# A change to a kernel

A Trainium2 kernel in Tile. Each change is traced through the code before it is run; then its result is given, and at the end why.

## The reference

~~~python
import jax, jax.numpy as jnp
from jax import lax
import numpy as np
D_MODEL = 2048
BATCH = 1
SEQ = 512
DEPTH = 1
D_RWKV = D_MODEL // 2
D_POOL = D_MODEL - D_RWKV
HEAD_SIZE = 64
N_HEADS = D_RWKV // HEAD_SIZE
DECAY_LORA = 64
ICLR_LORA = 64
VRES_LORA = 32
POOL_WINDOWS = (2, 4, 8, 16)
N_POOL_GROUPS = len(POOL_WINDOWS)
POOL_GROUP_DIM = D_POOL // N_POOL_GROUPS
D_PLE = 256
N_SHIFT = 3 * D_RWKV + DECAY_LORA + ICLR_LORA
N_IN = N_SHIFT + D_RWKV + 2 * D_POOL
RMS_EPS = 1e-6
GN_EPS = 64e-5
KK_EPS = 1e-12
kernel_name = "hybrid_rwkv7_multiscale_pool_trunk"
def rms_norm(x, g):
    xf = x.astype(jnp.float32)
    y = xf * lax.rsqrt(jnp.mean(xf * xf, axis=-1, keepdims=True) + RMS_EPS)
    return (y * g.astype(jnp.float32)).astype(x.dtype)
def token_shift(s):
    return jnp.pad(s, ((0, 0), (1, 0), (0, 0)))[:, :-1]
def wkv7_scan(r, w, k, v, kk, a):
    B, T, H, N = r.shape
    def step(S, inp):
        r_t, w_t, k_t, v_t, kk_t, a_t = inp
        sa = jnp.einsum('bhvk,bhk->bhv', S, -kk_t)
        S = (S * w_t[:, :, None, :]
             + sa[..., None] * (kk_t * a_t)[:, :, None, :]
             + v_t[..., None] * k_t[:, :, None, :])
        y_t = jnp.einsum('bhvk,bhk->bhv', S, r_t)
        return S, y_t
    xs = tuple(jnp.moveaxis(t, 1, 0) for t in (r, w, k, v, kk, a))
    S0 = jnp.zeros((B, H, N, N), jnp.float32)
    _, ys = lax.scan(step, S0, xs)
    return jnp.moveaxis(ys, 0, 1)
def head_group_norm(y, w, b):
    B, T, H, N = y.shape
    mean = jnp.mean(y, axis=-1, keepdims=True)
    var = jnp.mean(jnp.square(y - mean), axis=-1, keepdims=True)
    yn = (y - mean) * lax.rsqrt(var + GN_EPS)
    return yn.reshape(B, T, H * N) * w.astype(jnp.float32) + b.astype(jnp.float32)
def causal_multiscale_pool(u):
    B, T, _ = u.shape
    ug = u.astype(jnp.float32).reshape(B, T, N_POOL_GROUPS, POOL_GROUP_DIM)
    c = jnp.cumsum(ug, axis=1)
    pos = jnp.arange(1, T + 1, dtype=jnp.float32)
    means = []
    for g, win in enumerate(POOL_WINDOWS):
        cg = c[:, :, g]
        prev = jnp.pad(cg, ((0, 0), (win, 0), (0, 0)))[:, :T]
        cnt = jnp.minimum(pos, jnp.float32(win))
        means.append((cg - prev) / cnt[None, :, None])
    mean = jnp.stack(means, axis=2)
    return mean - ug
def setup_inputs(seed: int = 0) -> dict:
    key = jax.random.key(seed)
    ks = jax.random.split(key, 24)
    f32 = jnp.float32
    nrm = lambda k, s, sc: jax.random.normal(k, s, f32) * sc
    L = DEPTH
    return {
        "x": nrm(ks[0], (BATCH, SEQ, D_MODEL), 1.0),
        "p": nrm(ks[1], (DEPTH, BATCH, SEQ, D_PLE), 1.0),
        "norm_g": 1.0 + nrm(ks[2], (L, D_MODEL), 0.02),
        "w_in": nrm(ks[3], (L, D_MODEL, N_IN), D_MODEL ** -0.5),
        "mu": jax.random.uniform(ks[4], (L, N_SHIFT), f32),
        "w0": jax.random.uniform(ks[5], (L, D_RWKV), f32, minval=-6.0, maxval=1.0),
        "w_up": nrm(ks[6], (L, DECAY_LORA, D_RWKV), 0.1 * DECAY_LORA ** -0.5),
        "a0": nrm(ks[7], (L, D_RWKV), 0.1),
        "a_up": nrm(ks[8], (L, ICLR_LORA, D_RWKV), 0.1 * ICLR_LORA ** -0.5),
        "v0": nrm(ks[9], (L - 1, D_RWKV), 0.1),
        "v_down": nrm(ks[10], (L - 1, D_RWKV, VRES_LORA), D_RWKV ** -0.5),
        "v_up": nrm(ks[11], (L - 1, VRES_LORA, D_RWKV), 0.5 * VRES_LORA ** -0.5),
        "k_k": 0.85 + nrm(ks[12], (L, D_RWKV), 0.02),
        "k_a": 1.0 + nrm(ks[13], (L, D_RWKV), 0.02),
        "r_k": nrm(ks[14], (L, N_HEADS, HEAD_SIZE), 0.1),
        "ln_w": 1.0 + nrm(ks[15], (L, D_RWKV), 0.02),
        "ln_b": nrm(ks[16], (L, D_RWKV), 0.01),
        "w_pool": nrm(ks[17], (L, N_POOL_GROUPS, POOL_GROUP_DIM, POOL_GROUP_DIM), POOL_GROUP_DIM ** -0.5),
        "pool_scale": 0.5 + nrm(ks[18], (L, D_POOL), 0.05),
        "w_out": nrm(ks[19], (L, D_MODEL, D_MODEL), D_MODEL ** -0.5),
        "w_ple": nrm(ks[20], (L, D_PLE, D_MODEL), D_PLE ** -0.5),
        "w_pg": nrm(ks[21], (L, D_MODEL, D_MODEL), D_MODEL ** -0.5),
        "b_pg": nrm(ks[22], (L, D_MODEL), 0.01),
        "final_g": 1.0 + nrm(ks[23], (D_MODEL,), 0.02),
    }
def reference(x, p, norm_g, w_in, mu, w0, w_up, a0, a_up, v0, v_down, v_up, k_k, k_a, r_k,
              ln_w, ln_b, w_pool, pool_scale, w_out, w_ple, w_pg, b_pg, final_g):
    B, T, _ = x.shape
    dt = x.dtype
    f32 = jnp.float32
    v_first = None
    o1 = D_RWKV
    o2 = 2 * D_RWKV
    o3 = 3 * D_RWKV
    o4 = o3 + DECAY_LORA
    for i in range(DEPTH):
        h = rms_norm(x, norm_g[i])
        z = jnp.einsum('btd,dn->btn', h, w_in[i])
        zs = z[..., :N_SHIFT]
        g_rwkv = z[..., N_SHIFT:N_SHIFT + D_RWKV]
        u = z[..., N_SHIFT + D_RWKV:N_SHIFT + D_RWKV + D_POOL]
        g_pool = z[..., N_SHIFT + D_RWKV + D_POOL:]
        zs = zs + (token_shift(zs) - zs) * mu[i]
        r = zs[..., :o1]
        k = zs[..., o1:o2]
        v = zs[..., o2:o3]
        wd = zs[..., o3:o4]
        ad = zs[..., o4:]
        w_loglog = -jax.nn.softplus(-(w0[i] + jnp.tanh(wd) @ w_up[i])) - 0.5
        decay = jnp.exp(-jnp.exp(w_loglog.astype(f32)))
        a = jax.nn.sigmoid(a0[i] + ad @ a_up[i])
        if i == 0:
            v_first = v
        else:
            nu = jax.nn.sigmoid(v0[i - 1] + (v @ v_down[i - 1]) @ v_up[i - 1])
            v = v + (v_first - v) * nu
        kk = (k * k_k[i]).astype(f32).reshape(B, T, N_HEADS, HEAD_SIZE)
        kk = kk / jnp.maximum(jnp.linalg.norm(kk, axis=-1, keepdims=True), KK_EPS)
        k = k * (1.0 + (a - 1.0) * k_a[i])
        rh = r.astype(f32).reshape(B, T, N_HEADS, HEAD_SIZE)
        kh = k.astype(f32).reshape(B, T, N_HEADS, HEAD_SIZE)
        vh = v.astype(f32).reshape(B, T, N_HEADS, HEAD_SIZE)
        ah = a.astype(f32).reshape(B, T, N_HEADS, HEAD_SIZE)
        wh = decay.reshape(B, T, N_HEADS, HEAD_SIZE)
        y = wkv7_scan(rh, wh, kh, vh, kk, ah)
        y = head_group_norm(y, ln_w[i], ln_b[i])
        bonus = jnp.sum(rh * kh * r_k[i].astype(f32), axis=-1, keepdims=True) * vh
        y_rwkv = (y + bonus.reshape(B, T, D_RWKV)).astype(dt) * jax.nn.silu(g_rwkv)
        d = causal_multiscale_pool(u).astype(dt)
        y_pool = jnp.einsum('btgc,gcd->btgd', d, w_pool[i]).reshape(B, T, D_POOL)
        y_pool = y_pool * pool_scale[i] * jax.nn.silu(g_pool)
        y_mix = jnp.concatenate([y_rwkv, y_pool], axis=-1)
        x = x + jnp.einsum('btc,cd->btd', y_mix, w_out[i])
        gate = jax.nn.sigmoid(jnp.einsum('btd,de->bte', x, w_pg[i]) + b_pg[i])
        x = x + gate * jnp.einsum('btq,qd->btd', p[i], w_ple[i])
    return rms_norm(x, final_g)
_drawn_inputs = setup_inputs
def setup_inputs(seed=0):
    import zlib
    import numpy as np
    out = dict(_drawn_inputs(seed))
    spreads = {}
    factors = {'norm_g': 3.573,
     'w_up': 52.104,
     'a0': 3.607,
     'a_up': 3.809,
     'k_k': 200.0,
     'k_a': 7.509,
     'ln_w': 64.0,
     'ln_b': 200.0,
     'pool_scale': 21.985,
     'b_pg': 200.0,
     'final_g': 23.773,
     'p': 8.0,
     'w_ple': 8.0,
     'w_pg': 8.0}
    for name, (base, spread) in spreads.items():
        noise = np.random.default_rng([zlib.crc32(name.encode()), seed]).standard_normal(out[name].shape)
        drawn = base * np.exp(spread * noise) if base else spread * noise
        out[name] = __import__('jax').numpy.asarray(drawn.astype(out[name].dtype))
    for name, factor in factors.items():
        out[name] = (out[name] * factor).astype(out[name].dtype)
    return out
~~~

## The kernel

This version passes the check below. Parts that the changes do not touch are left out, as marked.

~~~python
import math
from contextlib import ExitStack
import concourse.bass as bass
import concourse.tile as tile
from concourse import mybir
from concourse.masks import make_identity
from concourse._compat import with_exitstack
F32 = mybir.dt.float32
F32R = mybir.dt.float32r
I32 = mybir.dt.int32
AF = mybir.ActivationFunctionType
ALU = mybir.AluOpType
P = 128
T = 512
D = 2048
KT = D // P
NT = T // P
DR = 1024
NJ = DR // P
LORA = 64
C = 64
NCH = T // C
DPLE = 256
WINDOWS = (2, 4, 8, 16)
O_R, O_K, O_V, O_L, O_G = 0, DR, 2 * DR, 3 * DR, 3 * DR + 128
O_U, O_GP = O_G + DR, O_G + 2 * DR
KAPPA = math.exp(-0.5)
CK = 4
@with_exitstack
def trunk_kernel(ctx: ExitStack, tc: tile.TileContext, x, p, norm_g, w_in, mu, w0, w_up, a0, a_up,
                 k_k, k_a, r_k, ln_w, ln_b, w_pool, pool_scale, w_out, w_ple, w_pg, b_pg, final_g, out):
    nc = tc.nc
    PSUM = bass.MemoryType.PSUM
    x, p, w_in, w_out, w_ple, w_pg = x[0], p[0, 0], w_in[0], w_out[0], w_ple[0], w_pg[0]
    out = out[0]
    cst = ctx.enter_context(tc.tile_pool(name="cst", bufs=1))
    dram = ctx.enter_context(tc.tile_pool(name="dram", bufs=2, space=bass.MemoryType.DRAM))
    wp = ctx.enter_context(tc.tile_pool(name="wp", bufs=4))
    hp = ctx.enter_context(tc.tile_pool(name="hp", bufs=1))
    s2 = ctx.enter_context(ExitStack())
    psA = s2.enter_context(tc.tile_pool(name="psA", bufs=2, space=PSUM))
    psM = s2.enter_context(tc.tile_pool(name="psM", bufs=3, space=PSUM))
    sx = ctx.enter_context(ExitStack())
    xp = sx.enter_context(tc.tile_pool(name="xp", bufs=4))
    psX = sx.enter_context(tc.tile_pool(name="psX", bufs=3, space=PSUM))
    xs = []
    def load_x(tt, parts):
        xt = xp.tile([P, D], F32, name=f"xt{tt}", tag="xt")
        w_ = D // parts
        for i in range(parts):
            nc.sync.dma_start(out=xt[:, i * w_:(i + 1) * w_], in_=x[tt * P:(tt + 1) * P, i * w_:(i + 1) * w_])
        xs.append(xt)
    load_x(0, 4)
    ngr = xp.tile([KT, P], F32, name="ngr", bufs=1)
    nc.sync.dma_start(out=ngr, in_=norm_g[0].rearrange("(r c) -> r c", c=P))
    load_x(1, 4)
    epsr = cst.tile([P, 1], F32, name="epsr")
    nc.gpsimd.memset(epsr, 1e-6)
    warm = cst.tile([P, 1], F32, name="warm")
    nc.scalar.activation(warm, epsr, AF.Sqrt)
    ident = cst.tile([P, P], F32, name="ident")
    make_identity(nc, ident)
    def keep_if(ap, pattern, cmp, base, mult, fill=0.0):
        nc.gpsimd.affine_select(out=ap, in_=ap, pattern=pattern, compare_op=cmp, fill=fill,
                                base=base, channel_multiplier=mult)
    blkf = xp.tile([P, P], F32, name="blkf", bufs=1)
# ... lines 67 to 69 left out
    blk = cst.tile([P, P], F32R, name="blk")
    nc.vector.tensor_copy(blk, blkf)
    seg = cst.tile([P, T], F32, name="seg")
    nc.gpsimd.memset(seg, 1.0)
    nc.gpsimd.memset(seg.rearrange("p (c t) -> p c t", t=C)[:, :, 0:1], 0.0)
    msk = cst.tile([P, 3, C], F32, name="msk")
# ... lines 76 to 80 left out
    i32 = cst.tile([P, 8, 32], F32, name="i32")
# ... lines 82 to 88 left out
    col, nr = {}, 0
    for n_, _, r_ in names:
        col[n_] = nr
        nr += r_
    prow = xp.tile([nr, P], F32, name="prow", bufs=1)
    prm = cst.tile([P, nr], F32, name="prm")
    ngc = cst.tile([P, KT], F32, name="ngc")
    dprm = cst.tile([P, 25 + 9 * 8], F32, name="dprm")
    def pc(n_, i):
        return prm[:, col[n_] + i:col[n_] + i + 1]
    def dp(o, i):
        return dprm[:, o + i:o + i + 1]
    hhi = hp.tile([P, KT, T], F32R, name="hhi", tag="ahi")
    hlo = hp.tile([P, KT, T], F32R, name="hlo", tag="alo")
    def wsplit(src, kt, n, nm):
        raw = wp.tile([P, kt, n], F32, name=f"raw_{nm}", tag="raw")
        nc.sync.dma_start(out=raw, in_=src)
        hi = wp.tile([P, kt, n], F32R, name=f"whi_{nm}", tag="whi")
        lo = wp.tile([P, kt, n], F32R, name=f"wlo_{nm}", tag="wlo")
        nc.scalar.copy(hi, raw)
        nc.vector.tensor_tensor(lo, raw, hi.bitcast(F32), ALU.subtract)
        return hi, lo
    def split(hi, lo, src):
        c_ = nc.scalar.copy(hi, src)
        nc.vector.tensor_tensor(lo, src, hi.bitcast(F32), ALU.subtract)
        return c_
    def rsqrt(y, v, t):
        nc.vector.tensor_scalar(y.bitcast(I32), v.bitcast(I32), -0.5, float(0x5F3759DF), ALU.mult, ALU.add)
        nc.vector.tensor_scalar(v, v, -0.5, None, ALU.mult)
        for _ in range(3):
            if v.shape[-1] * v.shape[1] == 1:
                nc.vector.scalar_tensor_tensor(t, y, v, y, ALU.mult, ALU.mult)
            else:
                nc.vector.tensor_tensor(t, y, v, ALU.mult)
                nc.vector.tensor_tensor(t, t, y, ALU.mult)
            nc.vector.scalar_tensor_tensor(y, t, 1.5, y, ALU.add, ALU.mult)
    pin = [False]
    def mm(*a, **k):
        i = nc.tensor.matmul(*a, **k)
        return tc.keep_in_program_order(i) if pin[0] else i
    def tr(*a):
        i = nc.tensor.transpose(*a)
        return tc.keep_in_program_order(i) if pin[0] else i
    def mm3(ps, wh, wl, xh, xl, first, last):
        mm(ps, wh, xh, start=first, stop=False)
        mm(ps, wh, xl, start=False, stop=False)
        return mm(ps, wl, xh, start=False, stop=last)
    plan, ready = [], {}
    def plan_cols(c0, nm):
        for c in range(KT // CK):
            plan.append((nm, c, w_in[c * CK * P:(c + 1) * CK * P, c0:c0 + P].rearrange("(k p) n -> p k n", p=P), CK, P))
    def chunk(nm, c, ahead=2):
        while (nm, c) not in ready or ahead > 0:
            if (nm, c) in ready:
                ahead -= 1
            if not plan:
                break
            n_, c_, src, kt, w_ = plan.pop(0)
            if (n_, c_) not in ready:
                ready[n_, c_] = wsplit(src, kt, w_, f"{n_}_{c_}")
        return ready.pop((nm, c))
    yd = dram.tile([KT, P, T], F32, name="yd", bufs=1)
    LORD = (2, "l", "l", "l", "l", 3)
# ... lines 152 to 154 left out
    EC = 512
# ... lines 156 to 164 left out
    pled = dram.tile([T, D], F32, name="pled", bufs=1)
# ... lines 166 to 185 left out
    def load_l():
        n_, c_, src, kt, w_ = plan.pop(0)
        raw = wp.tile([P, kt, w_], F32, name=f"raw_{n_}_{c_}", tag="raw")
        nc.sync.dma_start(out=raw, in_=src)
        lraw.append(raw)
# ... lines 191 to 195 left out
    for n_, src, r_ in names:
        flat = src[0].rearrange("h n -> (h n)") if n_ == "r_k" else src[0]
        nc.sync.dma_start(out=prow[col[n_]:col[n_] + r_, :], in_=flat.rearrange("(r c) -> r c", c=P))
    WPOS, SPOS = (5, 7, 9, 11), (5, 10)
    def stats(tt, parts=2):
        w_ = D // parts
        ss = xp.tile([P, parts], F32, name=f"ss{tt}", tag="ss")
        for i in range(parts):
            cs = slice(i * w_, (i + 1) * w_)
            junk = xp.tile([P, w_], F32, name=f"junk{tt}_{i}", tag=f"junk{i % 2}", bufs=2)
# ... lines 206 to 210 left out
        rs = xp.tile([P, 1], F32, name=f"rs{tt}", tag="rs")
# ... lines 212 to 221 left out
    pt = psM.tile([P, T], F32, name="pt_prm", tag="m")
# ... lines 223 to 225 left out
    zl = psA.tile([P, T], F32, name="zl", tag="acc")
    def half(hf):
        return slice(256 * hf, 256 * hf + 256)
    def xt_half(hf, d):
        hc = half(hf)
        pt = (psM, psX)[d % 2].tile([P, T], F32, name=f"pt_h{hf}_{d}", tag="mx"[d % 2])
        for i in range(2):
            src = xs[2 * hf + i][:, d * P:(d + 1) * P]
            nc.tensor.transpose(pt[:, i * P:(i + 1) * P], src, ident)
        nc.scalar.activation(hhi[:, d, hc], pt[:, 0:256], AF.Copy, scale=ngc[:, d:d + 1])
        nc.vector.scalar_tensor_tensor(hlo[:, d, hc], pt[:, 0:256], ngc[:, d:d + 1], hhi[:, d, hc].bitcast(F32),
                                       ALU.mult, ALU.subtract)
    def z_half(hf, d):
        hc = half(hf)
        wh, wl = wl_[d // CK]
        mm3(zl[:, hc], wh[:, d % CK, :], wl[:, d % CK, :], hhi[:, d, hc], hlo[:, d, hc], d == 0, d == KT - 1)
    wl_ = []
    for d in range(KT):
        xt_half(0, d)
        if d in WPOS:
            c = len(wl_)
            wh = wp.tile([P, CK, P], F32R, name=f"whi_l_{c}", tag="whi")
            wl = wp.tile([P, CK, P], F32R, name=f"wlo_l_{c}", tag="wlo")
# ... lines 249 to 257 left out
    pt = psM.tile([P, T], F32, name="pt_prm", tag="m")
# ... lines 259 to 262 left out
    for g, win in enumerate(WINDOWS):
        t_ = cst.tile([P, win], F32, name=f"rc{g}")
# ... lines 265 to 267 left out
    def derived(o, n_, cnt, m_, a_):
        nc.vector.tensor_scalar(dprm[:, o:o + cnt], prm[:, col[n_]:col[n_] + cnt], m_, a_, ALU.mult, ALU.add)
# ... lines 270 to 280 left out
    pp = spp.enter_context(tc.tile_pool(name="pp", bufs=2))
    s2a = ctx.enter_context(ExitStack())
    rw = s2a.enter_context(tc.tile_pool(name="rw", bufs=1))
    psS = s2a.enter_context(tc.tile_pool(name="psS", bufs=1, space=PSUM))
    psY = s2a.enter_context(tc.tile_pool(name="psY", bufs=2, space=PSUM))
    pin[0] = True
    wab = {}
    def load_ab(j):
        jc = slice(j * P, (j + 1) * P)
        w2 = []
        for nm, src in (("u", w_up), ("a", a_up)):
            raw = rw.tile([P, P], F32, name=f"{nm}r{j}", tag=f"l{nm}r")
            for h in range(2):
                nc.scalar.dma_start(out=raw[64 * h:64 * h + 64, :], in_=src[0, :, jc])
            w2.append((raw, rw.tile([P, P], F32R, name=f"{nm}s{j}", tag=f"l{nm}s")))
        wab[j] = w2
    load_ab(0)
    sbd = [rw.tile([P, P], F32, name=f"sbd{i}") for i in range(2)]
    zsp = [rw.tile([P, P], F32, name=f"zs{i}") for i in range(2)]
    uaz = [rw.tile([P, P], F32R, name=f"uaz{i}") for i in range(2)]
# ... lines 301 to 304 left out
    def shifted(ps, dst, mi):
        nc.scalar.activation(dst, ps, AF.Copy, scale=dp(0, mi))
        nc.vector.scalar_tensor_tensor(dst[:, 1:T], ps[:, 0:T - 1], pc("mu", mi), dst[:, 1:T], ALU.mult, ALU.add)
    def silu2(ps, dst):
        nc.scalar.activation(dst, ps, AF.Tanh, scale=0.5)
        nc.vector.scalar_tensor_tensor(dst, dst, 1.0, ps, ALU.add, ALU.mult)
    la = rw.tile([P, T], F32, name="la", tag="t", bufs=4)
    shifted(zl, la, 24)
    nc.scalar.activation(la[0:64, :], la[0:64, :], AF.Tanh)
    lal = rw.tile([P, T], F32R, name="lal")
    hh = []
    for nm, rows in (("u", slice(0, 64)), ("a", slice(64, 128))):
        dup = rw.tile([P, T], F32, name=f"dup_{nm}", tag="t", bufs=4)
        for h in range(2):
            nc.scalar.dma_start(out=dup[64 * h:64 * h + 64, :], in_=la[rows, :])
        t_ = rw.tile([P, T], F32R, name=f"{nm}hh")
# ... lines 321 to 326 left out
    def zcols(ps, nm):
        for c in range(KT // CK):
            wh, wl = chunk(nm, c)
            for k in range(CK):
                kk = c * CK + k
                mm3(ps, wh[:, k, :], wl[:, k, :], hhi[:, kk, :], hlo[:, kk, :], kk == 0, kk == KT - 1)
                place[0] = 3 * (kk + 1)
                yield 3
    def pool_unit(n):
        g, i = n // 4, n % 2
        win = WINDOWS[g]
        ps = psA.tile([P, T], F32, name=f"zb{n}", tag="acc")
        yield from zcols(ps, f"b{n}")
        if n % 4 < 2:
            u_ = pp.tile([P, T], F32, name=f"u{n}", tag="u")
# ... lines 342 to 344 left out
            while w_ < win:
                n_ = pp.tile([P, T], F32, name=f"sw{n}_{w_}", tag="sw")
# ... lines 347 to 351 left out
            if i == 0:
                dhl[g] = (pp.tile([P, 2, T], F32R, name=f"dh{g}", tag="dh", bufs=1),
                          pp.tile([P, 2, T], F32R, name=f"dl{g}", tag="dl", bufs=1))
            dh, dl = dhl[g]
            split(dh[:, i, :], dl[:, i, :], u_)
            return
        dh, dl = dhl[g]
        sgp = pp.tile([P, T], F32, name=f"sgp{n}", tag="sgp", bufs=1)
        silu2(ps, sgp)
        pq = psM.tile([P, T], F32, name=f"pp{n}", tag="m")
# ... lines 362 to 365 left out
        m = 2 * g + i
        nc.vector.scalar_tensor_tensor(sgp, pq, dp(73, m), sgp, ALU.mult, ALU.mult)
        nc.scalar.dma_start(out=yd[NJ + m], in_=sgp)
    phl, pn = [], []
    def embed_unit(ec):
        ws = [chunk(f"e{ec}_{k}", 0) for k in range(2)]
        for tt in range(NT):
            ts_ = slice(tt * P, (tt + 1) * P)
            pq = (psA, psM)[tt % 2].tile([P, EC], F32, name=f"pple{ec}_{tt}", tag=("acc", "m")[tt % 2])
# ... lines 375 to 382 left out
            t_ = pp.tile([P, EC], F32, name=f"ple{ec}_{tt}", tag=("u", "sw")[tt % 2])
            nc.scalar.copy(t_, pq)
            nc.scalar.dma_start(out=pled[ts_, ec * EC:(ec + 1) * EC], in_=t_)
            yield 3
    def stream():
        for kind, nm, j in jobs:
# ... lines 389 to 394 left out
            if kind == "p":
                for k in range(2):
                    pt = psM.tile([P, T], F32, name=f"ppt{k}", tag="m")
                    for tt in range(NT):
                        tr(pt[:, tt * P:(tt + 1) * P], pn[0][:, tt, k * P:(k + 1) * P], ident)
                    a_ = rw.tile([P, T], F32R, name=f"phi{k}", tag=("sk", "sr")[k], bufs=2)
                    b_ = rw.tile([P, T], F32R, name=f"plo{k}", tag=("sv", "sg")[k], bufs=2)
                    split(a_, b_, pt)
                    phl.append((a_, b_))
                yield 3
                continue
            ps = psA.tile([P, T], F32, name=f"z{nm}{j}", tag="acc")
            yield from zcols(ps, f"{nm}{j}")
            t_ = rw.tile([P, T], F32, name=f"s{nm}{j}", tag=f"s{nm}", bufs=2)
# ... lines 409 to 415 left out
    def pump(n):
        debt[0] += n
        while debt[0] > 0:
            c = next(big, None)
            if c is None:
                debt[0] = 0
                return
            debt[0] -= c
    def pump_to(n):
        debt[0] += n
        unit, half = sum(HC), HC[2]
        off = (place[0] + debt[0]) % unit
        debt[0] += min((-off, half - off, unit - off), key=abs)
        pump(0)
    def need(nm, j):
        while (nm, j) not in zt:
            if next(big, None) is None:
                assert (nm, j) in zt
        return zt[nm, j]
    pws, kks, late = {}, {}, [None]
    H1, H2, H3, H4, H5, HE = 6, 12, 20, 8, 13, 40
    def decay_and_rate(j):
        (ur, us), (ar_, as_) = wab.pop(j)
        for raw, st, z_, lo, hi in ((ur, us, uaz[0], slice(64, 128), slice(0, 64)),
                                    (ar_, as_, uaz[1], slice(0, 64), slice(64, 128))):
            nc.scalar.copy(st, raw)
            nc.scalar.copy(z_[hi, :], raw[hi, :])
            nc.vector.tensor_tensor(st[lo, :], raw[lo, :], st[lo, :].bitcast(F32), ALU.subtract)
        ps = psM.tile([P, T], F32, name=f"pu{j}", tag="m")
        mm(ps, us, uhh, start=True, stop=False)
        mm(ps, uaz[0], lal, start=False, stop=True)
        sig = rw.tile([P, T], F32, name=f"sig{j}", tag="t", bufs=4)
        nc.scalar.activation(sig, ps, AF.Tanh, scale=0.5, bias=dp(81, j))
        nc.vector.tensor_scalar(sig, sig, 0.5, 0.5, ALU.mult, ALU.add)
        nc.vector.tensor_tensor_scan(sig, seg, sig, 0.0, ALU.mult, ALU.add)
        pw = rw.tile([P, NCH, C + 1], F32, name=f"pw{j}", tag="pw", bufs=2)
        ipw = rw.tile([P, NCH, C], F32, name=f"ipw{j}", tag="ipw")
        nc.gpsimd.memset(pw[:, :, 0:1], 1.0)
        sig3 = sig.rearrange("p (c t) -> p c t", t=C)
        nc.scalar.activation(pw[:, :, 1:C + 1], sig3, AF.Exp, scale=-KAPPA)
        nc.scalar.activation(ipw, sig3, AF.Exp, scale=KAPPA)
        ps = psM.tile([P, T], F32, name=f"pa{j}", tag="m")
        mm(ps, as_, ahh, start=True, stop=False)
        mm(ps, uaz[1], lal, start=False, stop=True)
        tha = rw.tile([P, T], F32, name=f"tha{j}", tag="tha")
        nc.scalar.activation(tha, ps, AF.Tanh, scale=0.5, bias=dp(25, j))
        pws[j] = (pw, ipw, tha)
    st_ = {}
    def prepare_key(j):
        k_ = need("k", j)
        kk = rw.tile([P, T], F32, name=f"kk{j}", tag="kk")
        nc.scalar.activation(kk, k_, AF.Square, scale=pc("k_k", j))
        kqh = rw.tile([P, T], F32R, name=f"kqh{j}", tag="t", bufs=4)
        kql = rw.tile([P, T], F32R, name=f"kql{j}", tag="t", bufs=4)
        split(kqh, kql, kk)
        kks[j] = (kk, kqh, kql)
    def norm_key(j):
        kk, kqh, kql = kks[j]
        ps = psM.tile([P, T], F32, name=f"pss{j}", tag="m")
        mm(ps, blk, kqh, start=True, stop=False)
        mm(ps, blk, kql, start=False, stop=True)
        late[0] = nc.vector.tensor_scalar(kk, ps, 1e-24, None, ALU.max)
    def scale_key(j):
        k_, kk = need("k", j), kks[j][0]
        nc.vector.reciprocal(kk, kk)
        nc.vector.scalar_tensor_tensor(kk, k_, pc("k_k", j), kk, ALU.mult, ALU.mult)
        kks[j] = kk
    def prepare(j):
        k_, r_, v_ = need("k", j), need("r", j), need("v", j)
        pw, ipw, tha = pws.pop(j)
        kk = kks.pop(j)
        if j + 1 < NJ:
            load_ab(j + 1)
        ar = rw.tile([P, NCH // 2, 4, C], F32, name=f"ar{j}", tag="ar", bufs=2)
        bk = rw.tile([P, NCH // 2, 4, C], F32, name=f"bk{j}", tag="bk")
        k4 = kk.rearrange("p (q c t) -> p q c t", c=2, t=C)
        pw4 = pw.rearrange("p (q c) t -> p q c t", c=2)
        i4 = ipw.rearrange("p (q c) t -> p q c t", c=2)
        kp = rw.tile([P, T], F32, name=f"kp{j}", tag="kp")
        nc.vector.tensor_scalar(kp, tha, dp(33, j), dp(41, j), ALU.mult, ALU.add)
        nc.vector.tensor_tensor(kp, kp, k_, ALU.mult)
        nc.vector.tensor_scalar(tha, tha, 0.5, 0.5, ALU.mult, ALU.add)
        nc.vector.tensor_tensor(ar[:, :, 0::3, :], r_.rearrange("p (q c t) -> p q c t", c=2, t=C),
                                pw4[:, :, :, 1:C + 1], ALU.mult)
        nc.vector.tensor_tensor(bk[:, :, 0::3, :], kp.rearrange("p (q c t) -> p q c t", c=2, t=C), i4, ALU.mult)
        nc.vector.scalar_tensor_tensor(ar[:, :, 1:3, :], k_.rearrange("p (q c t) -> p q c t", c=2, t=C), dp(89, j),
                                       pw4[:, :, :, 0:C], ALU.mult, ALU.mult)
        nc.vector.tensor_tensor(kk, kk, tha, ALU.mult)
        nc.vector.tensor_tensor(bk[:, :, 1:3, :], k4, i4, ALU.mult)
        nc.vector.scalar_tensor_tensor(kp, r_, dp(49, j), kp, ALU.mult, ALU.mult)
        kph = rw.tile([P, T], F32R, name=f"kph{j}", tag="t", bufs=4)
        kpl = rw.tile([P, T], F32R, name=f"kpl{j}", tag="t", bufs=4)
        split(kph, kpl, kp)
        bkd = dram.tile([P, NCH * P], F32, name=f"bkd{j}", tag="bkd")
        nc.sync.dma_start(out=bkd, in_=bk.rearrange("p q s c -> p (q s c)"))
        st_[j] = dict(pw=pw, ar=ar, bk=bk, bkd=bkd, v_=v_, kp=(kph, kpl))
    bkn = rw.tile([P, NCH, P], F32, name="bkn")
    def turn_key(j, hf):
        cs = slice(4 * hf, 4 * hf + 4)
        nc.vector.transpose(bkn[:, cs, :].rearrange("p c (b k) -> p (c b) k", k=32),
                            st_[j]["bg"][:, cs, :, :].rearrange("p c b k -> p (c b) k"))
    def scores(j):
        ar, bk, v_ = (st_[j][n_] for n_ in ("ar", "bk", "v_"))
        kph, kpl = st_[j].pop("kp")
        mt = rw.tile([P, 2, 8, 2, C], F32, name=f"mt{j}", tag="mt", bufs=2)
        pm = [[psM.tile([P, T], F32, name=f"pm{j}_{par}0", tag="m"),
               psY.tile([P, T], F32, name=f"pm{j}_{par}1", tag="y")] for par in range(2)]
        for par in range(2):
            for q in range(4):
                for h in range(2):
                    rows = slice(64 * h, 64 * h + 64)
                    mm(pm[par][h][:, q * P:(q + 1) * P], bk[rows, q, 2 * par:2 * par + 2, :],
                       ar[rows, q, 2 * par:2 * par + 2, :], start=True, stop=True)
        for par in range(2):
            for h in range(2):
                nc.vector.tensor_tensor(mt[:, par, h::2, :, :],
                                        pm[par][h].rearrange("p (u a t) -> p u a t", u=4, a=2),
                                        msk[:, par:par + 2, :].unsqueeze(1).to_broadcast([P, 4, 2, C]), ALU.mult)
        ps = psM.tile([P, T], F32, name=f"pbo{j}", tag="m")
        mm(ps, blk, kph, start=True, stop=False)
        mm(ps, blk, kpl, start=False, stop=True)
        bv = rw.tile([P, T], F32, name=f"bv{j}", tag="bv", bufs=2)
        nc.vector.tensor_tensor(bv, ps, v_, ALU.mult)
        nd = dram.tile([2, 2, 8, 32, 32], F32, name=f"nd{j}", tag="nd")
        for par in range(2):
            pb = 64 * (1 - par)
            for b in range(2):
                rows = slice(pb + 32 * b, pb + 32 * b + 32)
                nc.sync.dma_start(out=nd[par, b].rearrange("u r c -> r u c"),
                                  in_=mt[rows, par, :, 1 - par, 32 * b:32 * b + 32])
        nb = []
        for i in range(2):
            t_ = rw.tile([P, 16, 32], F32, name=f"n32{j}_{i}", tag=("kk", "kp")[i])
            n_ = nc.sync.dma_start(out=t_, in_=nd[:, :, :, 16 * i:16 * i + 16, :].rearrange(
                "a b u r c -> (a b u) r c").unsqueeze(0).to_broadcast([4, 32, 16, 32]))
            nb.append(t_)
        bg = rw.tile([P, NCH, 4, 32], F32, name=f"bg{j}", tag="bk")
        with tc.issue_after(n_.ins):
            for q in range(4):
                nc.sync.dma_start(out=bg[32 * q:32 * q + 32],
                                  in_=st_[j]["bkd"].rearrange("(b k) (c q i) -> q k c b i", b=4, q=4, i=32)[q])
        st_[j].update(mt=mt, nb=nb, bv=bv, bg=bg)
    def invert(j):
        nb = st_[j].pop("nb")
        xw = rw.tile([P, 8, 32], F32, name=f"xw{j}", tag="xw")
        tm = rw.tile([P, 8, 32], F32, name=f"tm{j}", tag="tm")
        for s in range(31):
            n_, w_ = s // 4 + 1, 31 - s
            xin = i32 if s == 0 else xw
            nc.vector.tensor_tensor(tm[:, 0:n_, 0:w_], xin[:, 0:n_, s:s + 1].to_broadcast([P, n_, w_]),
                                    nb[s // 16][:, s % 16:s % 16 + 1, s + 1:32].to_broadcast([P, n_, w_]), ALU.mult)
            if s == 0:
                nc.gpsimd.tensor_copy(xw, i32)
            nc.vector.tensor_tensor(xw[:, 0:n_, s + 1:32], xw[:, 0:n_, s + 1:32], tm[:, 0:n_, 0:w_], ALU.add)
            yield
        xd = dram.tile([2, 2, 8, 8, 4, 32], F32, name=f"xd{j}", tag="xd")
        for q in range(4):
            nc.sync.dma_start(out=xd[:, :, :, :, q, :].rearrange("a b u i c -> (a b u) i c"),
                              in_=xw[32 * q:32 * q + 32])
        x1 = rw.tile([P, 8, C], F32, name=f"x1{j}", tag="x1", bufs=2)
        nc.gpsimd.memset(x1, 0.0)
        for par in range(2):
            pb = 64 * (1 - par)
            for b in range(2):
                nc.sync.dma_start(out=x1[pb + 32 * b:pb + 32 * b + 32, :, 32 * b:32 * b + 32],
                                  in_=xd[par, b].rearrange("u i q c -> (i q) u c"))
        st_[j]["x1"] = x1
    def gather(j):
        d = st_[j]
        v_, mt = d.pop("v_"), d["mt"]
        if j + 1 < NJ:
            prepare_key(j + 1)
            decay_and_rate(j + 1)
        uv = rw.tile([P, NCH, P], F32, name=f"uv{j}", tag="uv")
        ps = psY.tile([P, T], F32, name=f"pv{j}", tag="y")
        for tt in range(NT):
            tr(ps[:, tt * P:(tt + 1) * P], v_[:, tt * P:(tt + 1) * P], ident)
        pv = ps.rearrange("p (t c) -> p t c", c=P)
        nc.scalar.copy(uv[0:64, 0::2, :], pv[0:64])
        nc.scalar.copy(uv[64:128, 1::2, :], pv[64:128])
        if j == 0:
            turn_key(0, 0)
            turn_key(0, 1)
        pump(H4)
        d.update(uv=uv)
        if j + 1 < NJ:
            norm_key(j + 1)
        pump(H5)
        pump(HX)
        x1 = d["x1"]
        def units(fn):
            for u in range(8):
                for par in range(2):
                    fn(u, par, 64 * (1 - par))
        y1 = rw.tile([P, 8, 32], F32, name=f"y1{j}", tag="tm")
        with tc.issue_after(late[0].ins):
            yt = [nc.vector.transpose(y1[pb:pb + 32], x1[pb:pb + 32, :, 0:32]) for pb in (0, 64)]
        if j + 1 < NJ:
            with tc.issue_after(yt[0].ins), tc.issue_after(yt[1].ins):
                scale_key(j + 1)
        ps3 = psM.tile([P, 8, 32], F32, name=f"pq2{j}", tag="m")
        units(lambda u, par, pb: mm(ps3[pb + 32:pb + 64, u, :],
                                                  mt[pb:pb + 32, par, u, 1 - par, 32:64],
                                                  y1[pb:pb + 32, u, :], start=True, stop=True,
                                                  tile_position=(pb, pb + 32)))
        q2t = rw.tile([P, 8, 32], F32, name=f"q2{j}", tag="xw")
        with tc.high_priority(offset=HP):
            for pb in (0, 64):
                nc.scalar.copy(q2t[pb + 32:pb + 64], ps3[pb + 32:pb + 64])
        psv = psM.tile([P, 8, C], F32, name=f"pmv{j}", tag="m")
        units(lambda u, par, pb: mm(psv[pb:pb + 64, u, :], mt[64 - pb:128 - pb, par, u, 1 - par, :],
                                    uv[64 - pb:128 - pb, 2 * (u // 2) + par, 64 * (u % 2):64 * (u % 2) + 64],
                                    start=True, stop=True))
        ps4 = psM.tile([P, 8, 32], F32, name=f"px2{j}", tag="m")
        units(lambda u, par, pb: mm(ps4[pb:pb + 32, u, :], q2t[pb + 32:pb + 64, u, :],
                                                  x1[pb + 32:pb + 64, u, 32:64], start=True, stop=True,
                                                  tile_position=(pb + 32, pb)))
        for pb in (0, 64):
            nc.scalar.copy(x1[pb:pb + 32, :, 32:64], ps4[pb:pb + 32])
        mv = rw.tile([P, 4, P], F32, name=f"mv{j}", tag="mv")
        nc.scalar.copy(zsp[0][64:128, :].rearrange("p (h t) -> p h t", h=2), psv[64:128, 0:2, :])
        nc.scalar.copy(mv.rearrange("p q (h t) -> p (q h) t", h=2), psv)
        d["mv"] = mv
        pump(H1)
        if pending:
            pending.pop()()
        pump(H1)
    def recur(j, work, between):
        d = st_.pop(j)
        pw, ar, mt, bv, uv, mv, x1 = (d[n_] for n_ in ("pw", "ar", "mt", "bv", "uv", "mv", "x1"))
        hop = [0]
        HC1, HC2, HC3 = HC
        lead = [None]
        def step():
            hop[0] += 1
            if hop[0] > HS:
                with tc.issue_after(lead[0].ins):
                    for _ in range(HN):
                        next(work, None)
        ysb = rw.tile([P, NT, P], F32, name=f"ysb{j}", tag="t", bufs=4)
        pys = {}
        for ch in range(NCH):
            par, q = ch % 2, ch // 2
            pb = 64 * (1 - par)
            cur, nxt = sbd[ch % 2], sbd[(ch + 1) % 2]
            pcc = pw[:, ch, C:C + 1]
            sl = slice((ch % 4) * P, (ch % 4 + 1) * P)
            if ch % 4 == 0:
                pys[ch // 4] = psY.tile([P, T], F32, name=f"py{j}_{ch}", tag="y")
            py = pys[ch // 4]
            zs = zsp[par]
            if ch > 0:
                mm(py[:, sl], ar[:, q, 2 * par:2 * par + 2, :], cur, start=ch in (1, 4), stop=True,
                                 skip_group_check=True)
                with tc.high_priority(offset=HP):
                    lead[0] = nc.vector.tensor_tensor(zs[pb:pb + 64], py[pb:pb + 64, sl], mv[pb:pb + 64, q, :],
                                                      ALU.add)
                step()
                pump(HC1)
            if ch == NCH - 1 and j + 1 < NJ:
                with tc.issue_after(lead[0].ins):
                    turn_key(j + 1, 0)
                    turn_key(j + 1, 1)
            psu = psS.tile([P, T], F32, name=f"pu{j}_{ch}", tag="s")
            mm(psu[:, 0:P], x1[:, 2 * q:2 * q + 2, :], zs, start=True, stop=True)
            for h in range(2):
                hc = slice(64 * h, 64 * h + 64)
                with tc.high_priority(offset=HP):
                    nc.scalar.copy(uv[pb:pb + 64, ch, hc], psu[hc, hc])
            step()
            pump(HC2)
            if ch < NCH - 1:
                pss = psS.tile([P, T], F32, name=f"ps{j}_{ch}", tag="s")
                mm(pss[:, 0:P], bkn[:, ch, :], uv[:, ch, :], start=True, stop=True)
                for h in range(2):
                    hc = slice(64 * h, 64 * h + 64)
                    with tc.high_priority(offset=HP):
                        if ch == 0:
                            lead[0] = nc.vector.tensor_scalar(nxt[hc, hc], pss[hc, hc], pcc[hc], None, ALU.mult)
                        else:
                            lead[0] = nc.vector.scalar_tensor_tensor(nxt[hc, hc], pss[hc, hc], pcc[hc], s0p[hc, :],
                                                                     ALU.mult, ALU.add)
                s0p = rw.tile([P, C], F32, name=f"s0p{j}_{ch}", tag="s0p", bufs=2)
                pcn = pw[:, ch + 1, C:C + 1]
                if ch < NCH - 2:
                    for h in range(2):
                        hc = slice(64 * h, 64 * h + 64)
                        nc.gpsimd.tensor_scalar(s0p[hc, :], nxt[hc, hc], pcn[hc], None, ALU.mult)
            if ch == NCH - 1:
                for c0 in range(0, NCH, 4):
# ... lines 706 to 715 left out
                    for pr in range(2):
                        yr = slice(64 * pr, 64 * pr + 64)
                        nc.scalar.copy(ysb[yr, c0 // 2:c0 // 2 + 2, :], py4[yr, pr::2, :])
            step()
            if ch == 0:
# ... lines 721 to 725 left out
        st = rw.tile([P, 8, 6], F32, name=f"st{j}", tag="st")
        mvr = rw.tile([P, 8, 2], F32, name=f"mvr{j}", tag="mvr")
        y8 = ysb.rearrange("p q (h c) -> p (q h) c", h=2)
        for i in range(8):
            nc.vector.bn_stats(st[:, i, :], y8[:, i, :])
        for i in range(8):
            nc.vector.bn_aggr(mvr[:, i, :], st[:, i, :])
        rs8 = rw.tile([P, 8, 1], F32, name=f"rs8{j}", tag="rs8")
        ve8 = rw.tile([P, 8, 1], F32, name=f"ve8{j}", tag="ve8")
        nc.vector.tensor_scalar(ve8, mvr[:, :, 1:2], 64e-5, None, ALU.add)
        nt8 = rw.tile([P, 8, 1], F32, name=f"nt8{j}", tag="nt8")
        rsqrt(rs8, ve8, nt8)
        for i in range(8):
            nc.vector.tensor_scalar(y8[:, i, :], y8[:, i, :], mvr[:, i, 0:1], rs8[:, i, :],
                                    ALU.subtract, ALU.mult)
        def finish():
            sg = need("g", j)
            ps = psM.tile([P, T], F32, name=f"pyt{j}", tag="m")
            for tt in range(NT):
                tr(ps[:, tt * P:(tt + 1) * P], ysb[:, tt, :], ident)
            yo = rw.tile([P, T], F32, name=f"yo{j}", tag="t", bufs=4)
            nc.scalar.activation(yo, ps, AF.Identity, scale=dp(57, j), bias=dp(65, j))
            nc.vector.tensor_tensor(yo, yo, bv, ALU.add)
            nc.vector.tensor_tensor(yo, yo, sg, ALU.mult)
            nc.scalar.dma_start(out=yd[j], in_=yo)
        pending.append(finish)
    HC, HT, HX = (6, 9, 9), 130, 13
    HS, HN = 5, 2
    HP = 1000
    pending = []
    need("k", 0)
    need("r", 0)
    prepare_key(0)
    decay_and_rate(0)
    norm_key(0)
    scale_key(0)
# ... lines 762 to 769 left out
    for j in range(NJ):
        def between():
            pump(H3 if j + 1 < NJ else HC[2])
            if j + 1 < NJ:
                scores(j + 1)
                pump_to(H2)
        if j + 1 == NJ:
            pn.append(rw.tile([P, NT, DPLE], F32, name="pn", tag="ar", bufs=2))
            for h in range(2):
                nc.scalar.dma_start(out=pn[0][:, 2 * h:2 * h + 2, :],
                                    in_=p[256 * h:256 * h + 256, :].rearrange("(t p) q -> p t q", p=P))
        if j + 1 < NJ:
            prepare(j + 1)
        recur(j, invert(j + 1) if j + 1 < NJ else iter(()), between)
        if j + 1 < NJ:
            gather(j + 1)
    pump(HE)
    pending.pop()()
    s2a.close()
    psB = ctx.enter_context(tc.tile_pool(name="psB", bufs=3, space=PSUM))
    lp = ctx.enter_context(tc.tile_pool(name="lp", bufs=1))
    sy = ctx.enter_context(ExitStack())
    ymp = sy.enter_context(tc.tile_pool(name="ymp", bufs=1))
    yhi = ymp.tile([P, KT, T], F32R, name="yhi")
    ylo = ymp.tile([P, KT, T], F32R, name="ylo")
    AHEAD = 6
    def load_y(k):
        t_ = ymp.tile([P, T], F32, name=f"yin{k}", tag="yin", bufs=AHEAD)
        nc.scalar.dma_start(out=t_, in_=yd[k])
        split(yhi[:, k, :], ylo[:, k, :], t_)
    for k in order[:AHEAD]:
# ... lines 801 to 803 left out
    x2hi = hp.tile([P, KT, T], F32R, name="x2hi", tag="ahi")
    x2lo = hp.tile([P, KT, T], F32R, name="x2lo", tag="alo")
    x2d = dram.tile([T, D], F32, name="x2d", bufs=1)
    KEEP, LATE = 8, 4
    TP = 40
    nacc = [0]
    def acc_tile(nm):
        nacc[0] += 1
        pool, tag = (psB, "accb") if nacc[0] % 5 in (1, 2, 3) else (psA, "acc")
        return pool.tile([P, EC], F32, name=nm, tag=tag)
    def proj(w, hi_, lo_, ec, nm, ks=range(KT), tts=range(NT), keep=None, aside=None):
        acc = {tt: acc_tile(f"acc_{nm}{ec}_{tt}") for tt in tts}
        for i, k in enumerate(ks):
# ... lines 817 to 819 left out
            if (f"{nm}{ec}_{k}", 0) in ready:
                wh, wl = ready.pop((f"{nm}{ec}_{k}", 0))
            elif nm == "o" and ec == 0 and i < 4:
                wh, wl = chunk(f"{nm}{ec}_{k}", 0)
            elif keep is None or LATE <= i < KT - KEEP:
                wh, wl = wsplit(src, 1, EC, f"{nm}{ec}_{k}")
            else:
                raw = wp.tile([P, 1, EC], F32, name=f"raw_{nm}{ec}_{k}", tag="raw")
                nc.sync.dma_start(out=raw, in_=src)
                if i < 2:
                    if i == 0:
                        two = [pp.tile([P, 2, EC], F32R, name=f"{g}k", tag=g, bufs=1) for g in ("dh", "dl")]
                    wh, wl = (g[:, i:i + 1, :] for g in two)
                else:
                    own = i < KT - 4
                    wh, wl = ((kp_ if own else wp).tile([P, 1, EC], F32R, name=f"{g}k{k}",
# ... lines 836 to 838 left out
                if i >= LATE:
                    continue
            for tt in tts if keep is None or i >= LATE else tts[:-1]:
                ts_ = slice(tt * P, (tt + 1) * P)
                first = i == (LATE if keep is not None and tt == NT - 1 else 0)
                e_ = mm3(acc[tt], hi_[:, k, ts_], lo_[:, k, ts_], wh[:, 0, :], wl[:, 0, :], first, i == KT - 1)
            if aside is not None and i == 2:
                with tc.issue_after(e_.ins):
                    hi = aside()
                with tc.issue_after(hi.ins):
                    recall(0, lp)
        return acc
    ples = {}
    def recall(ec, pool):
        ples[ec] = []
        for tt in range(NT):
            t_ = pool.tile([P, EC], F32, name=f"pler{ec}_{tt}", tag="ple", bufs=4)
            nc.scalar.dma_start(out=t_, in_=pled[tt * P:(tt + 1) * P, ec * EC:(ec + 1) * EC])
            ples[ec].append(t_)
    for ec in range(D // EC):
        es = slice(ec * EC, (ec + 1) * EC)
        acc = proj(w_out, yhi, ylo, ec, "o", order)
        x2 = []
        for tt in range(NT):
            rows = slice(tt * P, (tt + 1) * P)
            t_ = pp.tile([P, EC], F32, name=f"x2_{ec}_{tt}", tag=("u", "sw")[tt // 2])
            nc.scalar.dma_start(out=t_, in_=x[rows, es])
            nc.vector.tensor_tensor(t_, acc[tt], t_, ALU.add)
            nc.scalar.dma_start(out=x2d[rows, es], in_=t_)
            x2.append(t_)
        def turn(ec=ec, x2=x2):
            for i in range(EC // P):
                pt = psM.tile([P, T], F32, name=f"px2_{ec}_{i}", tag="m")
                for tt in range(NT):
                    nc.tensor.transpose(pt[:, tt * P:(tt + 1) * P], x2[tt][:, i * P:(i + 1) * P], ident)
                hi = split(x2hi[:, 4 * ec + i, :], x2lo[:, 4 * ec + i, :], pt)
            return hi
# ... lines 876 to 878 left out
    with tc.tile_pool(name="fp", bufs=2) as fp, tc.tile_pool(name="kp_", bufs=1) as kp_:
        x3 = [fp.tile([P, D], F32, name=f"x3_{tt}", bufs=1) for tt in range(NT)]
        ssq = [fp.tile([P, D // EC + 1], F32, name=f"ssq{tt}", bufs=1) for tt in range(NT)]
        LAST = D // EC - 1
        WIDE, ENDS = 256, 6
        kept = {}
        def vectors(ec):
            es = slice(ec * EC, (ec + 1) * EC)
            bB = fp.tile([P, EC], F32, name=f"bB{ec}", tag="bB")
            nc.scalar.dma_start(out=bB, in_=b_pg[0:1, es].to_broadcast([P, EC]))
            gB = fp.tile([P, EC], F32, name=f"gB{ec}", tag="gB")
            nc.scalar.dma_start(out=gB, in_=final_g[es].unsqueeze(0).to_broadcast([P, EC]))
            return bB, gB
        sq = [None]
        def behind(i, of):
            tc.add_manual_dep(i.ins, of.ins.name, mybir.DependencyInfo(mybir.DependencyClass.NoSync,
                                                                       mybir.DependencyReason.DATA))
        def gate(acc, ec, tt, cs, part, begun=None):
# ... lines 897 to 903 left out
            else:
                all_ = (lp if ec == LAST else fp).tile([P, EC], F32, name=f"gt{ec}_{tt}", **(
# ... lines 906 to 924 left out
        def mean(tt, parts):
            rs = fp.tile([P, 1], F32, name=f"frs{tt}", tag="frs")
            nc.vector.tensor_reduce(rs, ssq[tt][:, 0:parts], mybir.AxisListType.X, ALU.add)
            nc.vector.tensor_scalar(rs, rs, 1.0 / D, 1e-6, ALU.mult, ALU.add)
            return rs
        def root(tt, rs):
            if tt < NT - 1:
                sq[0] = nc.scalar.activation(rs, rs, AF.Sqrt)
            else:
                nc.scalar.activation(rs, ssq[tt][:, LAST + 1:LAST + 2], AF.Sqrt, bias=rs, scale=1.0 / D)
            if tt < NT - 1:
                with tc.issue_after(sq[0].ins):
                    nc.scalar.activation(warm, epsr, AF.Tanh)
            nc.vector.reciprocal(rs, rs)
            return rs
# ... lines 940 to 955 left out
        def fetch(ec, tt):
            x2_ = fp.tile([P, EC], F32, name=f"x2r{ec}_{tt}", tag="x2r", bufs=4)
            nc.scalar.dma_start(out=x2_, in_=x2d[tt * P:(tt + 1) * P, ec * EC:(ec + 1) * EC])
            pre[tt] = (x2_, ple[tt])
# ... lines 960 to 977 left out
        for tt in range(NT):
            ts_ = slice(tt * P, (tt + 1) * P)
            def products(a_, ks, hc, first=False, last=True):
                for k in ks:
                    wh, wl = kept[k]
                    mm3(a_, x2hi[:, k, ts_], x2lo[:, k, ts_], wh[:, 0, hc], wl[:, 0, hc], first and k == ks[0],
                        last and k == ks[-1])
# ... lines 985 to 1008 left out
_INS = ["x", "p", "norm_g", "w_in", "mu", "w0", "w_up", "a0", "a_up", "k_k", "k_a", "r_k", "ln_w", "ln_b",
        "w_pool", "pool_scale", "w_out", "w_ple", "w_pg", "b_pg", "final_g"]
def kernel(**inputs):
# ... lines 1012 to 1016 left out
    for name in _INS:
        a = _np.ascontiguousarray(inputs[name])
        arrays[f"in_{name}_dram"] = a
        args.append(nc.dram_tensor(f"in_{name}_dram", a.shape, mybir.dt.from_np(a.dtype), kind="ExternalInput").ap())
    args.append(nc.dram_tensor("out_dram", (1, T, D), F32, kind="ExternalOutput").ap())
# ... lines 1022 to 1026 left out
~~~

## The check

Each version is built for the chip and then run in the instruction-level simulator with its race detector on. The run must end, and the outputs must be finite and agree with the reference within bounds. A version can fail by a data race, a semaphore race, a deadlock, NaN or inf, wrong values, a read of memory that it has not written, or a refusal by the build. The simulator fills memory that was never written with NaN and refuses most reads of bytes that still belong to an earlier tile. Tile gives a tile its slot at its first write; tiles of one tag take their slots in the order in which the code first writes them, while other ready work may be reordered; a deadlock over slots is found when the kernel is built. The race detector takes semaphore waits and drains, with what follows from them, as order. Queue order serves between TensorE's matmuls and transposes, except in the row-tile case below; on another engine it does not order a compute instruction's write after an earlier compute instruction's read, whatever the distance. It also counts as data races, when nothing orders them, two engines on one PSUM bank and 32-partition quadrant, reads included; two matmuls from different row tiles of one tiling mode into one bank and quadrant; and two Pool instructions in which different Q7 cores both read or both write the same 16 partitions, the cores being counted from each operand's start partition. A wait on an engine's compute instruction covers its earlier compute instructions. Most reads of SBUF or PSUM bytes last written under another tensor's name are refused, padding included.

## Change 1, to the kernel above

~~~diff
--- before.py
+++ after.py
@@ -432,7 +432,7 @@
             if next(big, None) is None:
                 assert (nm, j) in zt
         return zt[nm, j]
-    pws, kks, late = {}, {}, [None]
+    pws, kks, nrs = {}, {}, {}
     H1, H2, H3, H4, H5, HE = 6, 12, 20, 8, 13, 40
     def decay_and_rate(j):
         (ur, us), (ar_, as_) = wab.pop(j)
@@ -474,10 +474,21 @@
         ps = psM.tile([P, T], F32, name=f"pss{j}", tag="m")
         mm(ps, blk, kqh, start=True, stop=False)
         mm(ps, blk, kql, start=False, stop=True)
-        late[0] = nc.vector.tensor_scalar(kk, ps, 1e-24, None, ALU.max)
+        nc.scalar.copy(kk, ps)
+        nrd = dram.tile([2, T], F32, name=f"nrd{j}", tag="nrd")
+        nc.sync.dma_start(out=nrd, in_=kk[0::64, :])
+        nr = rw.tile([P, 8], F32, name=f"nr{j}", tag="nr")
+        nc.sync.dma_start(out=nr, in_=nrd.rearrange("h (p e) -> (h p) e", e=8))
+        nrs[j] = nr
     def scale_key(j):
         k_, kk = need("k", j), kks[j][0]
-        nc.vector.reciprocal(kk, kk)
+        nr = nrs.pop(j)
+        nc.vector.tensor_scalar(nr, nr, 1e-24, None, ALU.max)
+        nc.vector.reciprocal(nr, nr)
+        ird = dram.tile([2, T], F32, name=f"ird{j}", tag="ird")
+        nc.sync.dma_start(out=ird.rearrange("h (p e) -> (h p) e", e=8), in_=nr)
+        for h in range(2):
+            nc.sync.dma_start(out=kk[64 * h:64 * h + 64], in_=ird[h:h + 1].to_broadcast([64, T]))
         nc.vector.scalar_tensor_tensor(kk, k_, pc("k_k", j), kk, ALU.mult, ALU.mult)
         kks[j] = kk
     def prepare(j):
@@ -501,8 +512,11 @@
         nc.vector.scalar_tensor_tensor(ar[:, :, 1:3, :], k_.rearrange("p (q c t) -> p q c t", c=2, t=C), dp(89, j),
                                        pw4[:, :, :, 0:C], ALU.mult, ALU.mult)
         nc.vector.tensor_tensor(kk, kk, tha, ALU.mult)
-        nc.vector.tensor_tensor(bk[:, :, 1:3, :], k4, i4, ALU.mult)
-        nc.vector.scalar_tensor_tensor(kp, r_, dp(49, j), kp, ALU.mult, ALU.mult)
+        made = nc.vector.tensor_tensor(bk[:, :, 1:3, :], k4, i4, ALU.mult)
+        with tc.issue_after(made.ins):
+            nc.vector.scalar_tensor_tensor(kp, r_, dp(49, j), kp, ALU.mult, ALU.mult)
+            if gates:
+                gates.pop()()
         kph = rw.tile([P, T], F32R, name=f"kph{j}", tag="t", bufs=4)
         kpl = rw.tile([P, T], F32R, name=f"kpl{j}", tag="t", bufs=4)
         split(kph, kpl, kp)
@@ -608,10 +622,11 @@
                 for par in range(2):
                     fn(u, par, 64 * (1 - par))
         y1 = rw.tile([P, 8, 32], F32, name=f"y1{j}", tag="tm")
-        with tc.issue_after(late[0].ins):
-            yt = [nc.vector.transpose(y1[pb:pb + 32], x1[pb:pb + 32, :, 0:32]) for pb in (0, 64)]
+        yt = [nc.vector.transpose(y1[pb:pb + 32], x1[pb:pb + 32, :, 0:32]) for pb in (0, 64)]
+        with tc.issue_after(yt[0].ins), tc.issue_after(yt[1].ins):
+            end = normed.pop()() if normed else yt[1]
         if j + 1 < NJ:
-            with tc.issue_after(yt[0].ins), tc.issue_after(yt[1].ins):
+            with tc.issue_after(yt[0].ins), tc.issue_after(end.ins):
                 scale_key(j + 1)
         ps3 = psM.tile([P, 8, 32], F32, name=f"pq2{j}", tag="m")
         units(lambda u, par, pb: mm(ps3[pb + 32:pb + 64, u, :],
@@ -638,7 +653,7 @@
         d["mv"] = mv
         pump(H1)
         if pending:
-            pending.pop()()
+            gates.append(pending.pop()())
         pump(H1)
     def recur(j, work, between):
         d = st_.pop(j)
@@ -735,9 +750,15 @@
         nc.vector.tensor_scalar(ve8, mvr[:, :, 1:2], 64e-5, None, ALU.add)
         nt8 = rw.tile([P, 8, 1], F32, name=f"nt8{j}", tag="nt8")
         rsqrt(rs8, ve8, nt8)
-        for i in range(8):
-            nc.vector.tensor_scalar(y8[:, i, :], y8[:, i, :], mvr[:, i, 0:1], rs8[:, i, :],
-                                    ALU.subtract, ALU.mult)
+        def scale():
+            for i in range(8):
+                last = nc.vector.tensor_scalar(y8[:, i, :], y8[:, i, :], mvr[:, i, 0:1], rs8[:, i, :],
+                                               ALU.subtract, ALU.mult)
+            return last
+        if j + 1 < NJ:
+            normed.append(scale)
+        else:
+            scale()
         def finish():
             sg = need("g", j)
             ps = psM.tile([P, T], F32, name=f"pyt{j}", tag="m")
@@ -745,14 +766,16 @@
                 tr(ps[:, tt * P:(tt + 1) * P], ysb[:, tt, :], ident)
             yo = rw.tile([P, T], F32, name=f"yo{j}", tag="t", bufs=4)
             nc.scalar.activation(yo, ps, AF.Identity, scale=dp(57, j), bias=dp(65, j))
-            nc.vector.tensor_tensor(yo, yo, bv, ALU.add)
-            nc.vector.tensor_tensor(yo, yo, sg, ALU.mult)
-            nc.scalar.dma_start(out=yd[j], in_=yo)
+            def gate_out():
+                nc.vector.tensor_tensor(yo, yo, bv, ALU.add)
+                nc.vector.tensor_tensor(yo, yo, sg, ALU.mult)
+                nc.scalar.dma_start(out=yd[j], in_=yo)
+            return gate_out
         pending.append(finish)
     HC, HT, HX = (6, 9, 9), 130, 13
     HS, HN = 5, 2
     HP = 1000
-    pending = []
+    pending, normed, gates = [], [], []
     need("k", 0)
     need("r", 0)
     prepare_key(0)
@@ -780,11 +803,13 @@
                                     in_=p[256 * h:256 * h + 256, :].rearrange("(t p) q -> p t q", p=P))
         if j + 1 < NJ:
             prepare(j + 1)
+        elif gates:
+            gates.pop()()
         recur(j, invert(j + 1) if j + 1 < NJ else iter(()), between)
         if j + 1 < NJ:
             gather(j + 1)
     pump(HE)
-    pending.pop()()
+    pending.pop()()()
     s2a.close()
     psB = ctx.enter_context(tc.tile_pool(name="psB", bufs=3, space=PSUM))
     lp = ctx.enter_context(tc.tile_pool(name="lp", bufs=1))
~~~

### Trace

1. The diff, in order.
 - `late` becomes `nrs = {}`.
 - `norm_key`: the Vector max out of PSUM becomes `nc.scalar.copy(kk, ps)`. Two DMAs follow through DRAM tag `nrd` into a new SBUF tile `nr` of [128, 8].
 - `scale_key`: max and reciprocal run on `nr`. DRAM tag `ird` takes the result, and two broadcast DMAs write it into `kk`.
 - `prepare`: the last `kp` op goes behind `made`, and one gate closure is popped there, before `kph` and `kpl`.
 - `gather`: `yt` loses its edge to `late`, the closure in `normed` runs after `yt`, and `scale_key` comes after `end`. The popped `finish` now leaves its result in `gates`.
 - `recur`: the eight normalising ops on `y8` become `scale`, deferred unless j = 7. `finish` returns `gate_out`.
 - Main loop: an `elif gates` drain at j = 7, and `pending.pop()()()` at the end.

2. Shapes of the round trip. `kk[0::64, :]` selects partitions 0 and 64, giving [2, 512], which equals `nrd` [2, T]. The step of 64 rows is in dim 0 of a DMA operand. The Trainium skill's SBUF page requires a one-row partition step of compute engines; its DMA page says that the DGE takes the partition from dim 0, so this source addresses rows 0 and 64. `nrd.rearrange("h (p e) -> (h p) e", e=8)` has p = 64. The h step is 512 = 64*8, so h and p merge into one dim of step 8 and count 128. That matches `nr` [128, 8], and every element is written.

3. Does the way back invert the way out? `nr[64h+p, e]` holds the sum for head h at time 8p+e. `ird` is written through the same rearrangement, so `ird[h, 8p+e]` is its reciprocal. `ird[h:h+1].to_broadcast([64, T])` fills partitions 64h to 64h+63. The result equals the old `kk` if `blk` sums over each 64-row head. The lines filling `blkf` are left out, but heads are 64 rows and the old code used `ps` as the per-head sum on every row, so rows 0 and 64 carry it. The max 1e-24 still precedes the reciprocal. The values agree.

4. Operands. The ScalarE copy reads a PSUM bank and writes fp32 SBUF, which is legal. `nr` is SBUF fp32 for two in-place Vector ops. No DMA touches PSUM, none casts and none transposes. Each DMA destination names its elements once; only the source repeats. The local name `nr` inside `norm_key` and `scale_key` shadows the outer integer only within those functions.

5. Order on `kk`. `split(kqh, kql, kk)` reads it, the matmuls follow, and the copy overwrites it. The `nrd` DMA then reads rows 0 and 64, and later the two broadcast DMAs overwrite all rows. Can the DMA write pass the DMA read? It needs `ird`, which needs the reciprocal, which needs `nr`, which needs `nrd` landed, which needs the read complete. The chain is carried by data through tiles whose dependencies are tracked, so the read is done. `scalar_tensor_tensor(kk, k_, ...)` then reads both halves under the name `kk`, and the dependency on both DMAs is tracked.

6. Slots of `nr`; the tags `nrd`, `ird`. `nr` has one slot. `nr{j}` is last read by the `ird{j}` DMA in `scale_key(j)`, and `nr{j+1}` is first written in the next `norm_key`. `nrs.pop(j)` always follows `nrs[j] = nr`: once before the loop for 0, then inside `gather`. The DRAM tags are also used serially. SBUF growth is one tiny tile.

7. Closure counts. The lines that start up j = 0 are partly left out, but `normed` and `pending` are empty until `recur(0)` fills them, and `gates` until `gather(1)`.
 - j = 0: `prepare(1)` finds no gate. `recur(0)` appends scale 0 and finish 0. `gather(1)` runs scale 0, then finish 0, and stores gate 0.
 - j = 1: `prepare(2)` pops gate 0; `gather(2)` stores gate 1.
 - j = 6: `prepare(7)` pops gate 5; `gather(7)` runs scale 6 and finish 6 and stores gate 6.
 - j = 7: `elif gates` pops gate 6. `recur(7)` calls `scale()` at once, and `pending.pop()()()` runs finish 7 and its gate.
 All eight `yd[j]` are written, and each transpose of `ysb` follows its scale.

8. Tag `t`, four slots, with `ysb` unscaled for longer and `yo` alive longer. First writes per round: `kph`, `kpl`, `ysb`, `kqh`, `kql`, `sig`, `yo`. `kph(j+1)` and `kpl(j+1)` are released by the `pbo` matmuls of `scores(j+1)`, inside `recur(j)`. In `gather(j+1)`, `ysb(j)` plus `kqh`, `kql`, `sig` of j+2 make four. Scale needs no new `t` slot. `yo(j)` needs one: `sig` is freed by its two Exp ops, `kqh` and `kql` by `norm_key(j+2)`, and `ysb(j)` by the transposes before `yo`. Next come `kph(j+2)` and `kpl(j+2)`, after the gate in code. Even under strict rotation they take slots of `kqh` and `kql`, already finished. `kqh(j+3)` may take `yo(j)`'s slot, long after gate j. No cycle here.

9. Other tiles held longer. `mvr` and `rs8` have one slot: scale j is in `gather(j+1)`, before `recur(j+1)` writes them again. `bv` has two: gate j is in `prepare(j+2)`, while `bv(j+2)` is written by `scores(j+2)` in `recur(j+1)`, after it. This closes.

10. `sg`, two slots. Gate j reads `sg(j)` after one more `pump(H1)` and after `need("k"/"r"/"v", j+2)` in `prepare(j+2)`. Could `g(j+2)` be written in that gap? If so it would wait for the release of `sg(j)`. The order of `jobs` is left out. The H1 is 6 units, against 48 for one z tile. `sg` of j+2 is not wanted until `gather(j+3)`, so an early g is not shown by any printed line. At the end, `plo1` takes tag `sg`, but the "p" job reads `pn[0]`, appended at j = 7; the first pump after that is in `recur(7)`, after gate 6. Open only through unseen lines.

11. Edges on Vector. Does `issue_after` make a loop? The gate goes after `made`, and `made` depends on `kk`, `ipw` and the `bk` slot, none on gate j. Scale goes after `yt`, and `yt` needs only `x1` and the `tm` slot. `scale_key`'s Vector ops go after scale; its DMAs sit on another engine and get no edge. `ysb` transposes on TensorE come at the end of `gather`, later in pinned order than the matmuls that feed `x1`. `norm_key`'s matmuls precede them too. Every edge points backward in trace order.

12. Leftover uses of `late`: its printed uses are all replaced. `made`, `end` and `last` are each assigned before use, and `gate_out` is returned from `finish` in every case.

13. Weighing. Riskiest new access: the broadcast DMAs overwriting `kk` after the strided DMA read it. It closes by the data chain of step 5 and the tracked tile accesses. The only remainder is the unseen job order against two `sg` slots, which could be a slot deadlock. The printed lines support a pass.

Verdict before the run: it passes the check (chance of passing: 86 in 100).

### Result

The version passed the check.

## Why change 1 passed

A near version produced NaN or inf:

~~~text
NonfiniteError: yd_136 has 65536 nan elements, 100%
~~~

From that version to this one:

~~~diff
--- before.py
+++ after.py
@@ -804,4 +804,6 @@
         if j + 1 < NJ:
             prepare(j + 1)
+        elif gates:
+            gates.pop()()
         recur(j, invert(j + 1) if j + 1 < NJ else iter(()), between)
         if j + 1 < NJ:
~~~

The easiest place to break is the hand-over of gates. `gather` now runs `gates.append(pending.pop()())`, so `gate_out`, which holds `nc.scalar.dma_start(out=yd[j], in_=yo)`, waits for the next `prepare`. Inside the loop `prepare` is called only under `if j + 1 < NJ`. With NJ = 8, `gather(7)` in trip j = 6 stores gate 6, and trip j = 7 calls no `prepare`. The last call, `pending.pop()()()`, runs finish 7 and its own gate only. The line that keeps `yd[6]` written is `elif gates:` with `gates.pop()()`.

The near version lacks just that pair. There gate 6 stays in the list and nothing writes `yd[6]`, which `load_y` later reads with `in_=yd[k]`. The message counts 65536 NaN elements, 100%: one [P, T] block, 128 × 512. It names `yd_136` without the index; index 6 follows from the code. The deciding rule, that never-written memory is filled with NaN, is the check's.

The `nrd`/`ird` round trip also holds. The broadcast into `kk` needs `ird`, which needs `nr`, which needs `nrd` landed, so the earlier read of `kk` is finished. Every tile in that chain is tracked.

On a chip. No chip run of this version is shown, and a pass in the simulator leaves that open.

The trace in hindsight. Step 7 decided it: its recount of closures has "`elif gates` pops gate 6" and all eight `yd[j]` written, which is exactly the point the near version breaks. Step 13 instead named the broadcast into `kk` as the riskiest access. That chain does close, but the printed failure lay in the drain.

Recounted, under strict rotation seven first writes of tag `t` per round over four slots do bring `kph` and `kpl` onto the slots of `kqh` and `kql`, and one z tile is 16 × 3 = 48 units.

Step 10 rested on the left-out order of `jobs`; the pass settles that doubt for this build. Step 3 rested on the left-out filling of `blkf`, and the agreement with the reference settles it.

To carry over. When a software-pipelined loop defers a closure to a later call that is skipped on the last trip, count appends against pops trip by trip and find the line that drains the one left over.
